# A change to a kernel

A Trainium2 kernel in Tile. Each change is traced through the code before it is run; then its result is given, and at the end why.

## The inputs

From the reference program:

~~~python
D_MODEL = 1024
BATCH = 1
SEQ = 1024
DEPTH = 2
CHUNK = 64
N_META = 16
N_MIXERS = 2
N_FOX = (DEPTH + 1) // 2
N_RWKV = DEPTH // 2
D_INNER = D_MODEL
FOX_HEAD_DIM = 64
FOX_HEADS = D_INNER // FOX_HEAD_DIM
Q_BLOCK = 128
FOX_IN = 4 * D_INNER + FOX_HEADS
RWKV_HEAD = 64
RWKV_HEADS = D_INNER // RWKV_HEAD
LORA_W = 64
LORA_A = 64
RWKV_IN = 4 * D_INNER + LORA_W + LORA_A
NORM_EPS = 1e-6
GN_EPS = 64e-5
DECAY_SCALE = math.exp(-0.5)
kernel_name = 'fox_rwkv7_meta_hybrid'
_drawn_inputs = setup_inputs
def setup_inputs(seed: int = 0) -> dict:
    key = jax.random.key(seed)
    ks = jax.random.split(key, 20)
    f32 = jnp.float32
    D = D_MODEL
    nrm = lambda kk, shape, s: jax.random.normal(kk, shape, f32) * s
    return {
        'x': nrm(ks[0], (BATCH, SEQ, D), 1.0),
        'meta_tokens': nrm(ks[1], (N_META, D), 1.0),
        'norm_pre': 1.0 + nrm(ks[2], (DEPTH, D), 0.02),
        'norm_post': 1.0 + nrm(ks[3], (DEPTH, D), 0.02),
        'fox_w_in': nrm(ks[4], (N_FOX, D, FOX_IN), D ** -0.5),
        'fox_b_f': jax.random.uniform(ks[5], (N_FOX, FOX_HEADS), f32, 1.0, 5.0),
        'fox_w_out': nrm(ks[6], (N_FOX, D_INNER, D), D_INNER ** -0.5),
        'rwkv_w_in': nrm(ks[7], (N_RWKV, D, RWKV_IN), D ** -0.5),
        'rwkv_mu': jax.random.uniform(ks[8], (N_RWKV, RWKV_IN), f32, 0.0, 1.0),
        'rwkv_w0': -0.5 + nrm(ks[9], (N_RWKV, D_INNER), 0.5),
        'rwkv_w_up': nrm(ks[10], (N_RWKV, LORA_W, D_INNER), 0.5 * LORA_W ** -0.5),
        'rwkv_a0': nrm(ks[11], (N_RWKV, D_INNER), 0.1),
        'rwkv_a_up': nrm(ks[12], (N_RWKV, LORA_A, D_INNER), 0.5 * LORA_A ** -0.5),
        'rwkv_k_k': 0.85 + nrm(ks[13], (N_RWKV, D_INNER), 0.05),
        'rwkv_k_a': 1.0 + nrm(ks[14], (N_RWKV, D_INNER), 0.05),
        'rwkv_r_k': nrm(ks[15], (N_RWKV, RWKV_HEADS, RWKV_HEAD), 0.1),
        'rwkv_ln_w': 1.0 + nrm(ks[16], (N_RWKV, D_INNER), 0.02),
        'rwkv_ln_b': nrm(ks[17], (N_RWKV, D_INNER), 0.02),
        'rwkv_w_out': nrm(ks[18], (N_RWKV, D_INNER, D), D_INNER ** -0.5),
    }
def setup_inputs(seed=0):
    import zlib
    import numpy as np
    out = dict(_drawn_inputs(seed))
    spreads = {}
    factors = {}
    for name, (base, spread) in spreads.items():
        noise = np.random.default_rng([zlib.crc32(name.encode()), seed]).standard_normal(out[name].shape)
        drawn = base * np.exp(spread * noise) if base else spread * noise
        out[name] = __import__('jax').numpy.asarray(drawn.astype(out[name].dtype))
    for name, factor in factors.items():
        out[name] = (out[name] * factor).astype(out[name].dtype)
    return out
~~~

## The kernel

This version passes the check below. Parts that the changes do not touch are left out, as marked.

~~~python
import math
from contextlib import ExitStack
import concourse.bass as bass
import concourse.tile as tile
from concourse import mybir
from concourse._compat import with_exitstack
from concourse.masks import make_identity
F32 = mybir.dt.float32
F32R = mybir.dt.float32r
AF = mybir.ActivationFunctionType
ALU = mybir.AluOpType
AX = mybir.AxisListType
PSUM = bass.MemoryType.PSUM
P = 128
D = 1024
KT = D // P
META = 16
SEQ = 1024
L = SEQ + META
NT = (L + P - 1) // P
LP = NT * P
NH = 16
HD = 64
NP = NH // 2
NORM_EPS = 1e-6
GN_EPS = 64e-5
DECAY = math.exp(-0.5)
NEG = -1.0e30
FCH = ((0, 384), (384, 384), (768, 272))
HV = ((0, 528, 48, ((0, 5), (5, 4))), (528, 512, 0, ((0, 4), (4, 4))))
MB = 5
MC = 9
LAG = 2
QCH = ((0, 256), (256, 256), (512, 256), (768, 272))
def drive(*streams):
    live = [[g, float(total), 0.0] for g, total in streams if g is not None]
    while live:
        live.sort(key=lambda s: s[2] / s[1])
        s = live[0]
        try:
            next(s[0])
            s[2] += 1
        except StopIteration:
            live.pop(0)
def seq(*gens):
    for g in gens:
        yield from g
def run(*gens):
    for _ in seq(*gens):
        pass
@with_exitstack
def fox_rwkv_kernel(
# ... lines 53 to 56 left out
    rwkv_k_a, rwkv_r_k, rwkv_ln_w, rwkv_ln_b, rwkv_w_out,
    out, dbg=None,
):
    nc = tc.nc
    pe, act, dve, pool, sp = nc.tensor, nc.scalar, nc.vector, nc.gpsimd, nc.sync
    dram = ctx.enter_context(tc.tile_pool(name="dram", bufs=1, space=bass.MemoryType.DRAM))
    h1_dram = dram.tile([L, D], F32, tag="h1", name="h1")
    zf_dram = dram.tile([NP, P, L], F32, tag="zf", name="zf")
    zr_dram = dram.tile([NP, P, SEQ], F32, tag="zr", name="zr")
    const = ctx.enter_context(tc.tile_pool(name="const", bufs=1, reuse_waits="tile"))
    ident = const.tile([P, P], F32, tag="ident", name="ident")
    make_identity(nc, ident)
    act.preload_act_table_set("natural_log_exp_and_others")
    eps_t = const.tile([P, 1], F32, tag="eps", name="eps")
    pool.memset(eps_t, NORM_EPS)
    ones = const.tile([P, P], F32, tag="ones", name="ones")
    pool.memset(ones, 1.0)
    zeros = const.tile([P, P], F32, tag="zeros", name="zeros")
    pool.memset(zeros, 0.0)
    wp = ctx.enter_context(tc.tile_pool(name="w", bufs=2, reuse_waits="tile"))
    def tok(i):
        return min(P, L - i * P)
    def rstd_of(pool_, ss, n, tag):
        r = pool_.tile([P, 1], F32, tag=tag, name=tag)
        act.activation(r[:n], ss[:n], AF.Ln, bias=eps_t[:n], scale=1.0 / D)
        act.activation(r[:n], r[:n], AF.Exp, scale=-0.5)
        return r
    def u_tile(tiles, banks, small, h, n, gB, parts):
        sq, un = tiles
        ss = small.tile([P, 1], F32, tag="ss", name="ss")
# ... lines 87 to 89 left out
        for half in range(2):
            pt = banks[half]()
            for j in range(4):
                k = half * 4 + j
                pe.transpose(pt[:, j, :n], un[:n, k * P : (k + 1) * P], ident[:n, :n])
            ks = slice(half * 4, half * 4 + 4)
            for a, b, dst in parts:
                hi, lo = dst(0, ks), dst(1, ks)
                act.activation(hi, pt[:, :, a:b], AF.Copy)
                dve.tensor_tensor(out=lo, in0=pt[:, :, a:b], in1=hi.bitcast(F32), op=ALU.subtract)
    def bcast_row(row_ap):
        return row_ap.partition_broadcast(P)
    def load_w(w_in, col, name):
        hi = wp.tile([P, KT, P], F32R, tag="whi", name="whi")
        lo = wp.tile([P, KT, P], F32R, tag="wlo", name="wlo")
        wv = w_in[0, :, col : col + P].rearrange("(k p) f -> p k f", p=P)
        for k0 in range(0, KT, 4):
            ks = slice(k0, k0 + 4)
            raw = wp.tile([P, 4, P], F32, tag="wraw", name="wraw")
            sp.dma_start(raw, wv[:, ks, :])
            act.activation(hi[:, ks, :], raw, AF.Copy)
            pool.tensor_tensor(out=lo[:, ks, :], in0=raw, in1=hi[:, ks, :].bitcast(F32), op=ALU.subtract)
        return hi, lo
    def proj_chunk(ps, w, u, cols, width):
        hi, lo = w
        n = 0
        for a, b in ((hi, u[0]), (hi, u[1]), (lo, u[0])):
            for k in range(KT):
                pe.matmul(ps[:, :width], a[:, k, :], b[:, k, cols : cols + width], start=n == 0, stop=n == 3 * KT - 1)
                n += 1
                if n % 6 == 0:
                    yield
    fx = ExitStack()
    fps = ctx.enter_context(ExitStack())
    pj = fps.enter_context(tc.tile_pool(name="fpj", bufs=2, space=PSUM, reuse_waits="tile"))
    pst = fps.enter_context(tc.tile_pool(name="fst", bufs=2, space=PSUM, reuse_waits="tile"))
    pmx = fps.enter_context(tc.tile_pool(name="fmx", bufs=1, space=PSUM, reuse_waits="tile"))
    pmisc = fps.enter_context(tc.tile_pool(name="fms", bufs=1, space=PSUM, reuse_waits="tile"))
    up = fx.enter_context(tc.tile_pool(name="u", bufs=1, reuse_waits="tile"))
    fset = fx.enter_context(tc.tile_pool(name="fset", bufs=1, reuse_waits="tile"))
    vp = fx.enter_context(tc.tile_pool(name="fv", bufs=3, reuse_waits="tile"))
    ep = fx.enter_context(tc.tile_pool(name="fe", bufs=LAG + 1, reuse_waits="tile"))
    sp2 = fx.enter_context(tc.tile_pool(name="fs", bufs=2, reuse_waits="tile"))
    uF = [up.tile([P, KT, L], F32R, tag=f"u{n}", name=f"u{n}") for n in ("hi", "lo")]
    NS = 4
    QX, QY, KX, KY = [None] * NS, [None] * NS, [None] * NS, [None] * NS
    def set_tile(nm, s, dt=F32R):
        return fset.tile([P, LP], dt, tag=f"{nm}{s}", name=f"{nm}{s}")
    rows2 = fset.tile([P, 1], F32, tag="rows2", name="rows2")
    pool.affine_select(out=rows2, in_=ones[:, 0:1], pattern=[[0, 1]], compare_op=ALU.is_ge, fill=0.0,
                       base=-66, channel_multiplier=1)
    cmask = fset.tile([P, P], F32, tag="cmask", name="cmask")
    pool.affine_select(out=cmask, in_=zeros, pattern=[[-1, P]], compare_op=ALU.is_ge, fill=NEG,
                       base=0, channel_multiplier=1)
    def head_set(s):
        QX[s], QY[s], KX[s], KY[s] = (set_tile(nm, s) for nm in ("qx", "qy", "kx", "ky"))
        act.activation(QX[s][64:68, :], ones[64:68, 0:1].to_broadcast([4, LP]), AF.Copy)
        dve.tensor_copy(KX[s][64:68, :], rows2[64:68, :].to_broadcast([4, LP]))
        dve.tensor_copy(QX[s][0:64, L:LP], zeros[0:64, : LP - L])
        dve.tensor_copy(KX[s][0:64, L:LP], zeros[0:64, : LP - L])
        dve.tensor_copy(KY[s][:, L:LP], zeros[:, : LP - L])
    gB = set_tile("ky", 3, F32)[:, :D]
    act.dma_start(gB, bcast_row(norm_pre[0]))
    for i in range(NT):
        n = tok(i)
        h = set_tile(("qx", "qy", "kx")[i % 3], 2, F32)[:, :D]
        if i == 0:
            sp.dma_start(h[:META], meta_tokens)
            sp.dma_start(h[META:P], x[0, 0 : P - META])
        else:
            sp.dma_start(h[:n], x[0, i * P - META : i * P - META + n])
        banks = (lambda: pst.tile([P, 4, P], F32, tag="st", name="tp"),
                 lambda: pmisc.tile([P, 4, P], F32, tag="pv", name="tp", bufs=2))
        tiles = (set_tile("ky", 2, F32)[:, :D], set_tile(("qx", "qy")[i % 2], 3, F32)[:, :D])
        u_tile(tiles, banks, sp2, h, n, gB, [(0, n, lambda q, ks, c=slice(i * P, i * P + n): uF[q][:, ks, c])])
    bf = fset.tile([NH, 1], F32, tag="bf", name="bf")
    act.dma_start(bf, fox_b_f[0].rearrange("(p o) -> p o", o=1))
    cb_dram = dram.tile([NH, 2, L], F32, tag="cb", name="cb")
    w = (wp.tile([P, KT, P], F32R, tag="whi", name="whi"), wp.tile([P, KT, P], F32R, tag="wlo", name="wlo"))
    wv = fox_w_in[0, :, 4 * D : 4 * D + NH].rearrange("(k p) f -> p k f", p=P)
    for k0 in range(0, KT, 4):
        ks = slice(k0, k0 + 4)
        raw = wp.tile([P, 4, P], F32, tag="wraw", name="wraw")
        pool.memset(raw, 0.0)
        sp.dma_start(raw[:, :, :NH], wv[:, ks, :])
        act.activation(w[0][:, ks, :], raw, AF.Copy)
        pool.tensor_tensor(out=w[1][:, ks, :], in0=raw, in1=w[0][:, ks, :].bitcast(F32), op=ALU.subtract)
    xb = vp.tile([P, NT, P], F32R, tag="vv", name="xb").rearrange("p a b -> p (a b)").bitcast(F32)[:NH, :L]
    for c0, cw in FCH:
        ps = pj.tile([P, 512], F32, tag="pj", name="pj")
        run(proj_chunk(ps, w, uF, c0, cw))
        dve.tensor_scalar(out=xb[:, c0 : c0 + cw], in0=ps[:NH, :cw], scalar1=bf, scalar2=None, op0=ALU.add)
    e = sp2.tile([P, L], F32, tag="zb", name="lf")[:NH, :]
    dve.scalar_tensor_tensor(out=e, in0=xb, scalar=-1.0, in1=xb, op0=ALU.mult, op1=ALU.min)
    act.activation(e, e, AF.Exp)
    act.activation(e, e, AF.Ln, bias=1.0)
    dve.tensor_scalar(out=xb, in0=xb, scalar1=0.0, scalar2=None, op0=ALU.min)
    dve.tensor_tensor(out=e, in0=e, in1=xb, op=ALU.subtract)
    one_r = sp2.tile([P, L], F32, tag="zb", name="one_r")[:NH, :]
    dve.memset(one_r, 1.0)
    dve.tensor_tensor_scan(out=xb, data0=one_r, data1=e, initial=0.0, op0=ALU.mult, op1=ALU.add)
    cbs = [vp.tile([P, NT, P], F32R, tag="vv", name="cb").rearrange("p a b -> p (a b)")[:NH, :L] for _ in range(2)]
    dve.tensor_copy(cbs[0], xb)
    dve.tensor_tensor(out=cbs[1], in0=xb, in1=cbs[0].bitcast(F32), op=ALU.subtract)
    for r in range(2):
        sp.dma_start(cb_dram[:, r, :], cbs[r].bitcast(F32))
    VV, ZB = {}, {}
    def proj_v(p):
        w = load_w(fox_w_in, 2 * D + p * P, "v")
        for hh in range(2):
            VV[2 * p + hh] = vp.tile([P, NT, P], F32R, tag="vv", name="vv")
        for c0, cw in FCH:
            ps = pj.tile([P, 512], F32, tag="pj", name="pj")
            yield from proj_chunk(ps, w, uF, c0, cw)
            vt = sp2.tile([P, 3 * P], F32, tag="vt", name="vt")
            if cw < 3 * P:
                pool.memset(vt[:, cw:], 0.0)
            act.activation(vt[:, :cw], ps[:, :cw], AF.Copy)
            pt = pj.tile([P, 4, P], F32, tag="pj", name="vtp")
            for j in range(3):
                pe.transpose(pt[:, j, :], vt[:, j * P : (j + 1) * P], ident)
            gs = slice(c0 // P, c0 // P + 3)
            for hh in range(2):
                vv = VV[2 * p + hh]
                src = pt[:, :3, hh * HD : (hh + 1) * HD]
                hi, lo = vv[:, gs, hh * HD : (hh + 1) * HD], vv[:, gs, HD - hh * HD : P - hh * HD]
                act.activation(hi, src, AF.Copy)
                dve.tensor_tensor(out=lo, in0=src, in1=hi.bitcast(F32), op=ALU.subtract)
    def proj_g(p):
        w = load_w(fox_w_in, 3 * D + p * P, "g")
        for c0, cw in FCH:
            ps = pj.tile([P, 512], F32, tag="pj", name="pj")
            yield from proj_chunk(ps, w, uF, c0, cw)
            s = sp2.tile([P, 3 * P], F32, tag="sg", name="sg")[:, :cw]
            act.activation(s, ps[:, :cw], AF.Exp, scale=-1.0)
            act.activation(s, s, AF.Ln, bias=1.0)
            act.activation(s, s, AF.Exp, scale=-1.0)
            dve.tensor_tensor(out=s, in0=ps[:, :cw], in1=s, op=ALU.mult)
            pool.tensor_tensor(out=s, in0=s, in1=ZB[p][:, c0 : c0 + cw], op=ALU.mult)
            sp.dma_start(zf_dram[p, :, c0 : c0 + cw], s)
    def proj_k(p):
        sets = [(2 * p + hh) % NS for hh in range(2)]
        w = load_w(fox_w_in, D + p * P, "k")
        for c0, cw in FCH:
            ps = pj.tile([P, 512], F32, tag="pj", name="pj")
            yield from proj_chunk(ps, w, uF, c0, cw)
            c = slice(c0, c0 + cw)
            for hh, s in enumerate(sets):
                src = ps[hh * HD : (hh + 1) * HD, :cw]
                act.activation(KX[s][0:64, c], src, AF.Copy)
                act.activation(KY[s][64:128, c], src, AF.Copy)
                dve.tensor_tensor(out=KY[s][0:64, c], in0=src, in1=KX[s][0:64, c].bitcast(F32), op=ALU.subtract)
        for hh, s in enumerate(sets):
            sp.dma_start(KX[s][64:66, :L].bitcast(F32), cb_dram[2 * p + hh])
    def proj_q(p):
        sets = [(2 * p + hh) % NS for hh in range(2)]
        w = load_w(fox_w_in, p * P, "q")
        for c0, cw in FCH:
            ps = pj.tile([P, 512], F32, tag="pj", name="pj")
            yield from proj_chunk(ps, w, uF, c0, cw)
            c = slice(c0, c0 + cw)
            for hh, s in enumerate(sets):
                src = ps[hh * HD : (hh + 1) * HD, :cw]
                act.activation(QX[s][0:64, c], src, AF.Copy, scale=0.125)
                act.activation(QY[s][0:64, c], src, AF.Copy, scale=0.125)
                dve.scalar_tensor_tensor(out=QY[s][64:128, c], in0=src, scalar=0.125,
                                         in1=QX[s][0:64, c].bitcast(F32), op0=ALU.mult, op1=ALU.subtract)
    def head_max(h):
        s = h % NS
        qx, kx = QX[s], KX[s]
        off = sp2.tile([P, 3, NT], F32, tag="off", name="off")
        mx = sp2.tile([P, NT], F32, tag="mx", name="mx")
        junk = sp2.tile([P, P], F32, tag="jk", name="jk")
        for qt in range(NT):
            wd = min(L, (qt + 1) * P)
            d0 = qt * P
            lhs = qx[0:66, d0 : d0 + P]
            for j, n0 in enumerate(range(0, wd, 512)):
                n1 = min(wd, n0 + 512)
                ps = pmx.tile([P, 512], F32, tag="mx", name="psmx")
                pe.matmul(ps[:, : n1 - n0], lhs, kx[0:66, n0:n1], start=True, stop=True)
                o1 = min(n1, d0) - n0
                if o1:
                    dve.tensor_reduce(out=off[:, j, qt : qt + 1], in_=ps[:, :o1], axis=AX.X, op=ALU.max)
                if n1 > d0:
                    dw = wd - d0
                    dve.tensor_tensor_reduce(out=junk[:, :dw], in0=ps[:, o1 : o1 + dw], in1=cmask[:, :dw], scale=1.0,
                                             scalar=off[:, j, qt : qt + 1] if o1 else -3.0e38,
                                             op0=ALU.add, op1=ALU.max, accum_out=mx[:, qt : qt + 1])
                yield
        dve.tensor_tensor(out=mx[:, 4:], in0=mx[:, 4:], in1=off[:, 0, 4:], op=ALU.max)
        dve.tensor_tensor(out=mx[:, 8:], in0=mx[:, 8:], in1=off[:, 1, 8:], op=ALU.max)
        pt = pmx.tile([P, 512], F32, tag="mx", name="pmt")
        pe.transpose(pt[:NT, :P], mx, ident)
        mr = sp2.tile([NT, 2, P], F32R, tag="mr", name="mr")
        act.activation(mr[:, 0, :], pt[:NT, :P], AF.Copy, scale=-1.0)
        dve.scalar_tensor_tensor(out=mr[:, 1, :], in0=pt[:NT, :P], scalar=-1.0, in1=mr[:, 0, :].bitcast(F32),
                                 op0=ALU.mult, op1=ALU.subtract)
        for r in range(2):
            sp.dma_start(qx[66 + r : 67 + r, :].bitcast(F32), mr[:, r, :].bitcast(F32))
    def head_main(h):
        s = h % NS
        p, hh = divmod(h, 2)
        qx, qy, kx, ky = QX[s], QY[s], KX[s], KY[s]
        if hh == 0:
            ZB[p] = sp2.tile([P, L], F32, tag="zb", name="zb")
        r0 = hh * HD
        rs = slice(r0, r0 + HD)
        os_ = slice(HD - r0, P - r0)
        def scores(c, kt):
            q0, qw = c["q0"], c["qw"]
            kn = min(P, L - kt * P)
            o = max(0, kt * P - q0)
            w = qw - o
            cs = slice(q0 + o, q0 + qw)
            ks = slice(kt * P, kt * P + P)
            ps = pst.tile([P, 512], F32, tag="st", name="st")
            pe.matmul(ps[:, :w], ky[:, ks], qy[:, cs], start=True, stop=False)
            pe.matmul(ps[:, :w], kx[0:68, ks], qx[0:68, cs], start=False, stop=True)
            if kt == 0:
                c["acc"] = sp2.tile([P, 272], F32, tag="acc", name="acc")
            acc = c["acc"]
            ex = ep.tile([P, 272], F32, tag="ex", name="ex") if kt else acc
            eh = ep.tile([P, 272], F32R, tag="eh", name="eh")
            el = ep.tile([P, 272], F32R, tag="el", name="el")
            act.activation(ex[:kn, :w], ps[:kn, :w], AF.Exp)
            if kt * P < q0:
                act.activation(eh[:kn, :w], ex[:kn, :w], AF.Copy)
            else:
                dw = min(P, w)
                pool.affine_select(out=ex[:kn, :dw], in_=ex[:kn, :dw], pattern=[[1, dw]],
                                   compare_op=ALU.is_ge, fill=0.0, base=0, channel_multiplier=-1)
                dve.tensor_copy(eh[:kn, :w], ex[:kn, :w])
            dve.tensor_tensor(out=el[:kn, :w], in0=ex[:kn, :w], in1=eh[:kn, :w].bitcast(F32), op=ALU.subtract)
            if kt:
                pool.tensor_tensor(out=acc[:kn, o:qw], in0=acc[:kn, o:qw], in1=ex[:kn, :w], op=ALU.add)
            return eh, el, kn, o, w
        def values(c, kt, eh, el, kn, o, w):
            q0, qw, nk = c["q0"], c["qw"], c["nk"]
            if kt == 0:
                c["po"] = pmisc.tile([P, 512], F32, tag="pv", name="pv", bufs=2)
            po = c["po"]
            for n, e in enumerate((eh, el)):
                pe.matmul(po[:, o:qw], VV[h][:kn, kt, :], e[:kn, :w],
                          start=kt == 0 and n == 0, stop=kt == nk - 1 and n == 1)
        def finish(c):
            q0, qw, po = c["q0"], c["qw"], c["po"]
            pl = pmisc.tile([P, 512], F32, tag="ms", name="ms")
            pe.matmul(pl[:, :qw], ones, c["acc"][:, :qw], start=True, stop=True)
            rl = sp2.tile([P, 272], F32, tag="rl", name="rl")
            act.activation(rl[rs, :qw], pl[rs, :qw], AF.Ln)
            act.activation(rl[rs, :qw], rl[rs, :qw], AF.Exp, scale=-1.0)
            ol = sp2.tile([P, 272], F32, tag="ol", name="ol")
            act.activation(ol[rs, :qw], po[os_, :qw], AF.Copy)
            dve.tensor_tensor(out=ol[rs, :qw], in0=po[rs, :qw], in1=ol[rs, :qw], op=ALU.add)
            dve.tensor_tensor(out=ZB[p][rs, q0 : q0 + qw], in0=ol[rs, :qw], in1=rl[rs, :qw], op=ALU.mult)
        late = []
        for q0, qw in QCH:
            c = dict(q0=q0, qw=qw, nk=min(NT, (q0 + qw + P - 1) // P))
            for kt in range(c["nk"]):
                r = scores(c, kt)
                late.append(lambda c=c, kt=kt, r=r: values(c, kt, *r))
                if kt == c["nk"] - 1:
                    late[-1] = lambda c=c, kt=kt, r=r: (values(c, kt, *r), finish(c))
                if len(late) > LAG:
                    late.pop(0)()
                yield
        for f in late:
            f()
# ... lines 359 to 361 left out
    MAIN, MAX, PROJ = 21, 14, 12
    drive((head_max(0), MAX), (proj_v(0), PROJ))
    head_set(2)
    head_set(3)
    for p in range(NP):
        last = p == NP - 1
        a = (seq(proj_k(p + 1), proj_q(p + 1)), 2 * PROJ) if not last else (proj_g(p - 1), PROJ)
        drive((head_main(2 * p), MAIN), (head_max(2 * p + 1), MAX), a)
        if last:
            drive((head_main(2 * p + 1), MAIN), (proj_g(p), PROJ))
        else:
            b = (seq(proj_v(p + 1), proj_g(p - 1)), 2 * PROJ) if p else (proj_v(p + 1), PROJ)
            drive((head_main(2 * p + 1), MAIN), (head_max(2 * p + 2), MAX), b)
    fx.close()
    upool = ctx.enter_context(tc.tile_pool(name="ur", bufs=1, side="right", reuse_waits="tile"))
    UW = HV[0][1] + 2
    uR = [upool.tile([P, KT, UW], F32R, tag=f"r{n}", name=f"r{n}") for n in ("hi", "lo")]
    T1 = HV[1][0] - 1
    u2_dram = dram.tile([2, P, KT, L - T1], F32, tag="u2", name="u2")
    for t in uR:
        dve.tensor_copy(t[:, :, 0:1], zeros[:, :KT].rearrange("p (k o) -> p k o", o=1))
    def load_wo(wo, raw_of, src):
        whi = wo.tile([P, KT, D], F32R, tag="whi", name="wohi")
        wlo = wo.tile([P, KT, D], F32R, tag="wlo", name="wolo")
        for k in range(KT):
            raw = raw_of()
            sp.dma_start(raw, src[k * P : (k + 1) * P, :])
            act.activation(whi[:, k, :], raw, AF.Copy)
            dve.tensor_tensor(out=wlo[:, k, :], in0=raw, in1=whi[:, k, :].bitcast(F32), op=ALU.subtract)
        return whi, wlo
    def out_proj(halves, zhi, zlo, whi, wlo):
        for half, ps in enumerate(halves):
            cs = slice(half * 512, half * 512 + 512)
            m = 0
            for a, b in ((zhi, whi), (zhi, wlo), (zlo, whi)):
                for k in range(KT):
                    pe.matmul(ps, a[:, k, :], b[:, k, cs], start=m == 0, stop=m == 3 * KT - 1)
                    m += 1
    def post_norm(small, halves, jk, h, n, gpost):
        ss = small.tile([P, 2], F32, tag="ss2", name="ss2")
        for half, ps in enumerate(halves):
            act.activation(jk[:n, :512], ps[:n], AF.Square, accum_out=ss[:n, half : half + 1])
        dve.tensor_tensor(out=ss[:n, 0:1], in0=ss[:n, 0:1], in1=ss[:n, 1:2], op=ALU.add)
        r = rstd_of(small, ss[:, 0:1], n, "rstd2")
        for half, ps in enumerate(halves):
            cs = slice(half * 512, half * 512 + 512)
            dve.scalar_tensor_tensor(out=jk[:n, cs], in0=ps[:n], scalar=r[:n], in1=gpost[:n, cs], op0=ALU.mult, op1=ALU.mult)
        pool.tensor_tensor(out=h[:n], in0=h[:n], in1=jk[:n], op=ALU.add)
    with ExitStack() as fo:
        wo = fo.enter_context(tc.tile_pool(name="wo", bufs=1, reuse_waits="tile"))
        t2 = fo.enter_context(tc.tile_pool(name="t2", bufs=2, reuse_waits="tile"))
        whi, wlo = load_wo(wo, lambda: t2.tile([P, D], F32, tag="wor", name="wor"), fox_w_out[0])
        gpost = wo.tile([P, D], F32, tag="gpost", name="gpost")
        act.dma_start(gpost, bcast_row(norm_post[0]))
        gpre = wo.tile([P, D], F32, tag="gpre", name="gpre")
        act.dma_start(gpre, bcast_row(norm_pre[1]))
        for i in range(NT):
            n = tok(i)
            z = t2.tile([P, KT, P], F32, tag="z2", name="z2")
            if n < P:
                pool.memset(z, 0.0)
            sp.dma_start(z[:, :, :n], zf_dram[:, :, i * P : i * P + n].rearrange("k p t -> p k t"))
            h = t2.tile([P, D], F32, tag="h2", name="h2")
            if i == 0:
                sp.dma_start(h[:META], meta_tokens)
                sp.dma_start(h[META:P], x[0, 0 : P - META])
            else:
                sp.dma_start(h[:n], x[0, i * P - META : i * P - META + n])
            zhi = t2.tile([P, KT, P], F32R, tag="zhi", name="zhi")
            zlo = t2.tile([P, KT, P], F32R, tag="zlo", name="zlo")
            act.activation(zhi, z, AF.Copy)
            dve.tensor_tensor(out=zlo, in0=z, in1=zhi.bitcast(F32), op=ALU.subtract)
            if i % 2:
                halves = [pmisc.tile([P, 512], F32, tag="pv", name="pm", bufs=2) for _ in range(2)]
            else:
                halves = [pj.tile([P, 512], F32, tag="pj", name="pm") for _ in range(2)]
            out_proj(halves, zhi, zlo, whi, wlo)
            jk = t2.tile([P, D], F32, tag="junk", name="junk")
            post_norm(t2, halves, jk, h, n, gpost)
            sp.dma_start(h1_dram[i * P : i * P + n, :], h[:n])
            t0, t1 = i * P, i * P + n
            parts = []
            if t0 <= HV[0][1]:
                e = min(t1, HV[0][1] + 1)
                parts.append((0, e - t0, lambda q, ks, c=slice(t0 + 1, e + 1): uR[q][:, ks, c]))
            if t1 > T1:
                f = max(t0, T1)
                us = [t2.tile([P, KT, P], F32R, tag=f"us{q}", name=f"us{q}") for q in range(2)]
                parts.append((f - t0, n, lambda q, ks, us=us, w=t1 - f: us[q][:, ks, :w]))
            banks = [lambda: pst.tile([P, 4, P], F32, tag="st", name="tp")] * 2
            u_tile((jk, t2.tile([P, D], F32, tag="un", name="un")), banks, t2, h, n, gpre, parts)
            if t1 > T1:
                for q in range(2):
                    sp.dma_start(u2_dram[q, :, :, f - T1 : t1 - T1], us[q][:, :, : t1 - f].bitcast(F32))
    fps.close()
    drp = ctx.enter_context(tc.tile_pool(name="drp", bufs=2, space=bass.MemoryType.DRAM))
    with ExitStack() as rx:
        rc = rx.enter_context(tc.tile_pool(name="rc", bufs=1, reuse_waits="tile"))
        r1 = rx.enter_context(tc.tile_pool(name="r1", bufs=1, reuse_waits="tile"))
        r2 = rx.enter_context(tc.tile_pool(name="r2", bufs=2, reuse_waits="tile"))
        rb = rx.enter_context(tc.tile_pool(name="rb", bufs=6, reuse_waits="tile"))
        rr = rx.enter_context(tc.tile_pool(name="rr", bufs=3, reuse_waits="tile"))
        pj = rx.enter_context(tc.tile_pool(name="rpj", bufs=2, space=PSUM, reuse_waits="tile"))
        psc = rx.enter_context(tc.tile_pool(name="rsc", bufs=1, space=PSUM, reuse_waits="tile"))
        pch = rx.enter_context(tc.tile_pool(name="rch", bufs=1, space=PSUM, reuse_waits="tile"))
        A, B = slice(0, 64), slice(64, 128)
        hsl = (A, B)
        vrow = r1.tile([P, 256], F32, tag="pr", name="vrow")[:, :P]
        off = {}
        n = 0
        for nm, t, cnt in (("mu", rwkv_mu, 33), ("w0", rwkv_w0, 8), ("a0", rwkv_a0, 8), ("kk", rwkv_k_k, 8),
                           ("ka", rwkv_k_a, 8), ("rk", rwkv_r_k, 8), ("lw", rwkv_ln_w, 8), ("lb", rwkv_ln_b, 8)):
            src = t[0] if nm != "rk" else t[0].rearrange("h d -> (h d)")
            act.dma_start(vrow[n : n + cnt, :], src.rearrange("(t p) -> t p", p=P))
            off[nm] = n
            n += cnt
        pv = psc.tile([P, 512], F32, tag="sc0", name="sc0")
        pe.transpose(pv[:, :n], vrow[:n, :], ident[:n, :n])
        vec = rc.tile([P, n], F32, tag="vec", name="vec")
        dve.tensor_copy(vec, pv[:, :n])
        omu = rc.tile([P, 33], F32, tag="omu", name="omu")
        dve.tensor_scalar(out=vec[:, 24:32], in0=vec[:, 24:32], scalar1=0.5, scalar2=None, op0=ALU.mult)
        dve.tensor_scalar(out=omu, in0=vec[:, 0:33], scalar1=-1.0, scalar2=1.0, op0=ALU.mult, op1=ALU.add)
        dve.tensor_scalar(out=omu[:, 24:32], in0=vec[:, 24:32], scalar1=-1.0, scalar2=0.5, op0=ALU.mult, op1=ALU.add)
        for nm in ("w0", "a0", "ka"):
            o = off[nm]
            dve.tensor_scalar(out=vec[:, o : o + 8], in0=vec[:, o : o + 8], scalar1=0.5, scalar2=None, op0=ALU.mult)
        oka = rc.tile([P, 8], F32, tag="oka", name="oka")
        dve.tensor_scalar(out=oka, in0=vec[:, off["ka"] : off["ka"] + 8], scalar1=-1.0, scalar2=1.0, op0=ALU.mult, op1=ALU.add)
        def col(nm, p):
            return vec[:, off[nm] + p : off[nm] + p + 1]
        m_le = rc.tile([P, HD], F32, tag="mle", name="mle")
        m_lt = rc.tile([P, HD], F32, tag="mlt", name="mlt")
        bsum = rc.tile([P, P], F32, tag="bsum", name="bsum")
        cent = rc.tile([P, P], F32, tag="cent", name="cent")
        pool.memset(bsum, 0.0)
        for hs in hsl:
            pool.memset(bsum[hs, hs], 1.0)
            for m, bs in ((m_le, 0), (m_lt, -1)):
                pool.affine_select(out=m[hs], in_=ones[hs, :HD], pattern=[[1, HD]], compare_op=ALU.is_ge, fill=0.0,
                                   base=bs, channel_multiplier=-1)
        dve.scalar_tensor_tensor(out=cent, in0=bsum, scalar=-1.0 / HD, in1=ident, op0=ALU.mult, op1=ALU.add)
        bs2 = rc.tile([P, 2], F32, tag="bs2", name="bs2")
        dve.tensor_copy(bs2[:, 0:1], bsum[:, 0:1])
        dve.tensor_copy(bs2[:, 1:2], bsum[:, HD : HD + 1])
        nhalf = rc.tile([P, 8], F32, tag="nhalf", name="nhalf")
        pool.memset(nhalf, -0.5)
        rst = rc.tile([P, MB, HD], F32, tag="rst", name="rst")
        pool.memset(rst, 1.0)
        pool.memset(rst[:, :, 0:1], 0.0)
        ML = MC * HD
        TW = rc.tile([P, ML], F32R, tag="TW", name="TW")
        TA = rc.tile([P, ML], F32R, tag="TA", name="TA")
        rS = rc.tile([P, 2, ML], F32, tag="rS", name="rS")
        vSs = [rc.tile([P, 2, ML], F32, tag=f"vS{n}", name=f"vS{n}") for n in range(2)]
        Es = [rc.tile([P, 2, ML], F32, tag=f"E{n}", name=f"E{n}") for n in range(2)]
        G = rc.tile([P, 2, ML], F32, tag="G", name="G")
        LTs = [rc.tile([P, 4 * MC, HD], F32, tag=f"LT{n}", name=f"LT{n}") for n in range(2)]
        for t in LTs:
            pool.memset(t[32:64, :, 0:32], 0.0)
        Sst = rc.tile([P, NP, HD], F32, tag="Sst", name="Sst")
        pool.memset(Sst, 0.0)
        def span(v, b):
            t0, n, pad, blocks = HV[v]
            c0, m = blocks[b]
            lo = pad if b == 0 else 0
            return c0 * HD, m * HD, lo, c0 * HD + lo - pad
        def mix(v, b, ps, j, dst):
            _, bw, lo, _ = span(v, b)
            nt = bw - lo
            tmp = r2.tile([P, MB * HD], F32, tag="mt", name="mt")
            act.activation(tmp[:, :nt], ps[:, 0:nt], AF.Identity, scale=vec[:, j : j + 1])
            dve.scalar_tensor_tensor(out=dst, in0=ps[:, 1 : nt + 1], scalar=omu[:, j : j + 1], in1=tmp[:, :nt],
                                     op0=ALU.mult, op1=ALU.add)
        def r_proj(v, b, w):
            _, bw, lo, u0 = span(v, b)
            ps = pj.tile([P, 512], F32, tag="pj", name="pj")
            run(proj_chunk(ps, w, uR, u0, bw - lo + 2))
            return ps
        def r_lora(v):
# ... lines 542 to 545 left out
            for b in range(2):
# ... lines 547 to 549 left out
                lw = r2.tile([P, MB * HD], F32, tag="ks", name="ks")
                mix(v, b, ps, 32, lw[:, :nt])
                th = r2.tile([P, MB * HD], F32, tag="tw", name="tw")
                act.activation(th[0:64, :nt], lw[0:64, :nt], AF.Tanh)
                cs = slice(c0 + lo, c0 + bw)
                act.activation(TW[0:64, cs], th[0:64, :nt], AF.Copy)
                dve.tensor_tensor(out=TW[64:128, cs], in0=th[0:64, :nt], in1=TW[0:64, cs].bitcast(F32), op=ALU.subtract)
                act.activation(TA[64:128, cs], lw[64:128, :nt], AF.Copy)
                dve.tensor_tensor(out=TA[0:64, cs], in0=lw[64:128, :nt], in1=TA[64:128, cs].bitcast(F32), op=ALU.subtract)
        def r_stage1(s):
# ... lines 560 to 562 left out
            s["gam"] = r2.tile([P, 2, MC], F32, tag="gam", name="gam")
            s["ssd"] = drp.tile([4, MC * HD], F32, tag="ssd", name="ssd")
            pad = HV[v][2]
            for i in range(2):
# ... lines 567 to 576 left out
                for nm, t in (("wu", rwkv_w_up), ("au", rwkv_a_up)):
                    raw = r1.tile([P, P], F32, tag="luraw", name="luraw")
                    for hs in hsl:
                        sp.dma_start(raw[hs, :], t[0, :, p * P : (p + 1) * P])
                    hi = r1.tile([P, P], F32R, tag=nm + "h", name=nm + "h")
                    lo_ = r1.tile([P, P], F32R, tag=nm + "l", name=nm + "l")
# ... lines 583 to 591 left out
        def r_kblock(s, i, p, b, ps, lws):
# ... lines 593 to 597 left out
            F = lambda t: t.rearrange("p c t -> p (c t)")[:, :bw]
            kS = r2.tile([P, MB, HD], F32, tag="ks", name="ks")
# ... lines 600 to 603 left out
            for nm, (hi, lo_), T, half in (("tw", lws[0], TW, A), ("ta", lws[1], TA, B)):
                ps = psc.tile([P, 512], F32, tag="sc0" if half is A else "sc1", name="sc0")
                pe.matmul(ps[:, :bw], hi, T[:, cs], start=True, stop=False)
                pe.matmul(ps[:, :bw], lo_[half], T[half, cs], start=False, stop=True)
                t = r2.tile([P, MB, HD], F32, tag=nm, name=nm)
# ... lines 609 to 612 left out
            gi = r1.tile([P, MB, HD], F32, tag="gi", name="gi")
            dve.tensor_tensor_scan(out=F(gi), data0=F(rst), data1=F(thw), initial=0.0, op0=ALU.mult, op1=ALU.add)
            g65 = r1.tile([P, MB, HD + 1], F32, tag="g65", name="g65")
# ... lines 616 to 619 left out
            kk = r1.tile([P, MB, HD], F32, tag="kk", name="kk")
            dve.tensor_scalar(out=F(kk), in0=F(kS), scalar1=col("kk", p), scalar2=None, op0=ALU.mult)
            act.activation(F(thw), F(kk), AF.Square)
            ps = psc.tile([P, 512], F32, tag="sc0", name="sc0")
            pe.matmul(ps[:2, :bw], bs2, F(thw), start=True, stop=True)
            ssr = r1.tile([2, MB * HD], F32, tag="ssr", name="ssr")
            act.activation(ssr[:, :bw], ps[:2, :bw], AF.Copy)
            act.dma_start(s["ssd"][2 * i : 2 * i + 2, cs], ssr[:, :bw])
            AR = rb.tile([P, MB, 3, HD], F32, tag="AR", name="AR")
            PQ = rb.tile([P, MB, 2, HD], F32, tag="PQ", name="PQ")
            BK = rb.tile([P, MB, 2, HD], F32, tag="BK", name="BK")
# ... lines 631 to 636 left out
            kf = r1.tile([P, MB, HD], F32, tag="kf", name="kf")
# ... lines 638 to 644 left out
            ps = psc.tile([P, 512], F32, tag="sc1", name="sc1")
            pe.matmul(ps[:, :bw], bsum, rS[:, i, cs], start=True, stop=True)
            E = s["E"][:, i, cs]
            dve.tensor_tensor(out=E, in0=ps[:, :bw], in1=s["vS"][:, i, cs], op=ALU.mult)
            pool.tensor_scalar(out=E, in0=E, scalar1=col("lb", p), scalar2=None, op0=ALU.add)
            for j0 in range(0, nck, 4):
                m = min(4, nck - j0)
                js = slice(j0, j0 + m)
                pss = [psc.tile([P, 4, 2, HD], F32, tag=f"sc{hh}", name=f"sc{hh}") for hh in range(2)]
# ... lines 654 to 664 left out
        def r_invert(s):
            nu = 4 * s["nck"]
            NU = 2 * nu
            LT = s["LT"]
            ltd = drp.tile([64, 4 * MC, HD], F32, tag="ltd", name="ltd")
            act.dma_start(ltd[:, :nu, :], LT[64:128, :nu, :])
            lu = r1.tile([P, 4 * MC, 32], F32, tag="lu", name="lu")[:NU, :32, :]
            g = r1.tile([P, 32], F32, tag="g", name="g")[:NU]
# ... lines 673 to 682 left out
            tu = r1.tile([P, 32, 32], F32, tag="tu", name="tu")[:NU]
            pr = r1.tile([P, 256], F32, tag="pr", name="pr")[:NU]
# ... lines 685 to 694 left out
            ttd = drp.tile([8 * MC, 32, 32], F32, tag="ttd", name="ttd")
# ... lines 696 to 700 left out
            tg = r1.tile([P, 4 * MC, 32], F32, tag="lu", name="tg")
# ... lines 702 to 704 left out
            for u0 in range(0, nu, 16):
                m = min(16, nu - u0)
                ps = pch.tile([P, 16, 32], F32, tag=f"ch{n % 2}", name=f"mg{n % 2}")
# ... lines 708 to 711 left out
            for u0 in range(0, nu, 16):
                m = min(16, nu - u0)
                ps = pch.tile([P, 16, 32], F32, tag=f"ch{n % 2}", name=f"mg{n % 2}")
# ... lines 715 to 718 left out
        def r_stage2(s):
            v, q = s["v"], s["q"]
            for i in range(2):
                p = 2 * q + i
                w = load_w(rwkv_w_in, 3 * D + p * P, "g")
                for b in range(2):
# ... lines 725 to 728 left out
                    th = r2.tile([P, MB * HD], F32, tag="mt", name="mt")
# ... lines 730 to 732 left out
        def r_prep(s, i, c):
            m = min(2, s["nck"] - c)
            t = rr.tile([P, 2, 4, HD], F32, tag="rhs", name="rhs")
            w3 = rr.tile([P, 2, 2, HD], F32, tag="w3", name="w3")
            pv = pch.tile([P, 8, HD], F32, tag="vt", name="vt")
# ... lines 738 to 747 left out
        def r_scan(s):
# ... lines 749 to 757 left out
            for c in range(nck):
                e = c % 2
                lastc = c == nck - 1
                if not (v == 0 and c == 0) and y0 is None:
                    y0 = c
                    Y = pch.tile([P, 2, 4, HD], F32, tag="Y", name="Y")
                for i in range(2):
# ... lines 765 to 767 left out
                    S = (t[A, 3, :], t[B, 2, :])
                    ps = pch.tile([P, 8, HD], F32, tag=f"ch{i}", name=f"ch{i}")
                    zs = r1.tile([64, 2, HD], F32, tag=f"zs{i}", name=f"zs{i}")
# ... lines 771 to 778 left out
                    if not (lastc and v == 1):
                        sg = r1.tile([P, HD], F32, tag=f"Sg{i}", name=f"Sg{i}")
# ... lines 781 to 801 left out
        def r_fin(s, c0, Y):
            y = r2.tile([P, 2, 4, HD], F32, tag="y", name="y")
            act.activation(y, Y, AF.Copy)
            var = r2.tile([P, 8], F32, tag="va", name="va")
            yv = y.rearrange("p i c d -> p (i c) d")
            z = [r1.tile([P, 4, HD], F32, tag=f"z{i}", name=f"z{i}") for i in range(2)]
# ... lines 808 to 816 left out
            for i in range(2):
                p = 2 * s["q"] + i
                pt = pch.tile([P, 4, 2, HD], F32, tag="vt", name="vt")
# ... lines 820 to 846 left out
    with ExitStack() as ro:
        wo = ro.enter_context(tc.tile_pool(name="rwo", bufs=1, reuse_waits="tile"))
        wr = ro.enter_context(tc.tile_pool(name="rwr", bufs=2, reuse_waits="tile"))
        t2 = ro.enter_context(tc.tile_pool(name="rt2", bufs=2, reuse_waits="tile"))
        pm = ro.enter_context(tc.tile_pool(name="rpm", bufs=2, space=PSUM, reuse_waits="tile"))
        act.preload_act_table_set("natural_log_exp_and_others")
        whi = wo.tile([P, KT, D], F32R, tag="whi", name="wohi")
        wlo = wo.tile([P, KT, D], F32R, tag="wlo", name="wolo")
        for k in range(KT):
            raw = wr.tile([P, D], F32, tag="wor", name="wor")
# ... lines 857 to 859 left out
        gpost = wo.tile([P, D], F32, tag="gpost", name="gpost")
        act.dma_start(gpost, bcast_row(norm_post[1]))
        for i in range(SEQ // P):
            z = t2.tile([P, KT, P], F32, tag="z2", name="z2")
            sp.dma_start(z, zr_dram[:, :, i * P : (i + 1) * P].rearrange("k p t -> p k t"))
            h = t2.tile([P, D], F32, tag="h2", name="h2")
            sp.dma_start(h, h1_dram[META + i * P : META + (i + 1) * P, :])
            zhi = t2.tile([P, KT, P], F32R, tag="zhi", name="zhi")
            zlo = t2.tile([P, KT, P], F32R, tag="zlo", name="zlo")
            act.activation(zhi, z, AF.Copy)
            dve.tensor_tensor(out=zlo, in0=z, in1=zhi.bitcast(F32), op=ALU.subtract)
            ps = pm.tile([P, D], F32, tag="pm", name="pm")
# ... lines 872 to 878 left out
            jk = t2.tile([P, D], F32, tag="junk", name="junk")
            ss = t2.tile([P, 1], F32, tag="ss", name="ss")
# ... lines 881 to 885 left out
_INS = ['x', 'meta_tokens', 'norm_pre', 'norm_post', 'fox_w_in', 'fox_b_f', 'fox_w_out', 'rwkv_w_in', 'rwkv_mu',
        'rwkv_w0', 'rwkv_w_up', 'rwkv_a0', 'rwkv_a_up', 'rwkv_k_k', 'rwkv_k_a', 'rwkv_r_k', 'rwkv_ln_w',
        'rwkv_ln_b', 'rwkv_w_out']
_OUTS = [((1, 1024, 1024), 'float32')]
def kernel(**inputs):
# ... lines 891 to 897 left out
    for name in _INS:
        a = _np.ascontiguousarray(inputs[name])
        arrays[f"in_{name}_dram"] = a
        args.append(nc.dram_tensor(f"in_{name}_dram", a.shape, _mybir.dt.from_np(a.dtype), kind="ExternalInput").ap())
    for i, (shape, dtype) in enumerate(_OUTS):
        dt = _mybir.dt.from_np(_np.dtype(dtype))
        args.append(nc.dram_tensor(f"out_{i}_dram", shape, dt, kind="ExternalOutput").ap())
# ... lines 905 to 910 left out
~~~

## The check

Each version is built for the chip and then run in the instruction-level simulator with its race detector on. The run must end, and the outputs must be finite and agree with the reference within bounds. A version can fail by a data race, a semaphore race, a deadlock, NaN or inf, wrong values, a read of memory that it has not written, or a refusal by the build. The simulator fills memory that was never written with NaN and refuses most reads of bytes that still belong to an earlier tile. Tile gives a tile its slot at its first write; tiles of one tag take their slots in the order in which the code first writes them, while other ready work may be reordered; a deadlock over slots is found when the kernel is built. The race detector takes semaphore waits and drains, with what follows from them, as order. Queue order serves between TensorE's matmuls and transposes, except in the row-tile case below; on another engine it does not order a compute instruction's write after an earlier compute instruction's read, whatever the distance. It also counts as data races, when nothing orders them, two engines on one PSUM bank and 32-partition quadrant, reads included; two matmuls from different row tiles of one tiling mode into one bank and quadrant; and two Pool instructions in which different Q7 cores both read or both write the same 16 partitions, the cores being counted from each operand's start partition. A wait on an engine's compute instruction covers its earlier compute instructions. Most reads of SBUF or PSUM bytes last written under another tensor's name are refused, padding included.

## Change 1, to the kernel above

~~~diff
--- before.py
+++ after.py
@@ -198,23 +198,31 @@
         w = load_w(fox_w_in, 2 * D + p * P, "v")
         for hh in range(2):
             VV[2 * p + hh] = vp.tile([P, NT, P], F32R, tag="vv", name="vv")
+        pend = []
         for c0, cw in FCH:
             ps = pj.tile([P, 512], F32, tag="pj", name="pj")
-            yield from proj_chunk(ps, w, uF, c0, cw)
+            for n, _ in enumerate(proj_chunk(ps, w, uF, c0, cw)):
+                if n == 1 and pend:
+                    pend.pop(0)()
+                yield
             vt = sp2.tile([P, 3 * P], F32, tag="vt", name="vt")
             if cw < 3 * P:
                 pool.memset(vt[:, cw:], 0.0)
             act.activation(vt[:, :cw], ps[:, :cw], AF.Copy)
-            pt = pj.tile([P, 4, P], F32, tag="pj", name="vtp")
-            for j in range(3):
-                pe.transpose(pt[:, j, :], vt[:, j * P : (j + 1) * P], ident)
-            gs = slice(c0 // P, c0 // P + 3)
-            for hh in range(2):
-                vv = VV[2 * p + hh]
-                src = pt[:, :3, hh * HD : (hh + 1) * HD]
-                hi, lo = vv[:, gs, hh * HD : (hh + 1) * HD], vv[:, gs, HD - hh * HD : P - hh * HD]
-                act.activation(hi, src, AF.Copy)
-                dve.tensor_tensor(out=lo, in0=src, in1=hi.bitcast(F32), op=ALU.subtract)
+            def turn(vt=vt, c0=c0):
+                pt = pj.tile([P, 4, P], F32, tag="pj", name="vtp")
+                for j in range(3):
+                    pe.transpose(pt[:, j, :], vt[:, j * P : (j + 1) * P], ident)
+                gs = slice(c0 // P, c0 // P + 3)
+                for hh in range(2):
+                    vv = VV[2 * p + hh]
+                    src = pt[:, :3, hh * HD : (hh + 1) * HD]
+                    hi, lo = vv[:, gs, hh * HD : (hh + 1) * HD], vv[:, gs, HD - hh * HD : P - hh * HD]
+                    act.activation(hi, src, AF.Copy)
+                    dve.tensor_tensor(out=lo, in0=src, in1=hi.bitcast(F32), op=ALU.subtract)
+            pend.append(turn)
+        yield
+        pend.pop(0)()
     def proj_g(p):
         w = load_w(fox_w_in, 3 * D + p * P, "g")
         for c0, cw in FCH:
@@ -279,6 +287,7 @@
                 yield
         dve.tensor_tensor(out=mx[:, 4:], in0=mx[:, 4:], in1=off[:, 0, 4:], op=ALU.max)
         dve.tensor_tensor(out=mx[:, 8:], in0=mx[:, 8:], in1=off[:, 1, 8:], op=ALU.max)
+        yield
         pt = pmx.tile([P, 512], F32, tag="mx", name="pmt")
         pe.transpose(pt[:NT, :P], mx, ident)
         mr = sp2.tile([NT, 2, P], F32R, tag="mr", name="mr")
@@ -343,23 +352,30 @@
             act.activation(ol[rs, :qw], po[os_, :qw], AF.Copy)
             dve.tensor_tensor(out=ol[rs, :qw], in0=po[rs, :qw], in1=ol[rs, :qw], op=ALU.add)
             dve.tensor_tensor(out=ZB[p][rs, q0 : q0 + qw], in0=ol[rs, :qw], in1=rl[rs, :qw], op=ALU.mult)
-        late = []
+        late, ends, done = [], [], []
+        def advance():
+            if ends and len(done) >= ends[0][0]:
+                finish(ends.pop(0)[1])
+            if late:
+                late.pop(0)()
+            done.append(0)
         for q0, qw in QCH:
             c = dict(q0=q0, qw=qw, nk=min(NT, (q0 + qw + P - 1) // P))
             for kt in range(c["nk"]):
                 r = scores(c, kt)
                 late.append(lambda c=c, kt=kt, r=r: values(c, kt, *r))
                 if kt == c["nk"] - 1:
-                    late[-1] = lambda c=c, kt=kt, r=r: (values(c, kt, *r), finish(c))
+                    ends.append((len(done) + len(late) + 1, c))
                 if len(late) > LAG:
-                    late.pop(0)()
+                    advance()
                 yield
-        for f in late:
-            f()
+        while late or ends:
+            advance()
+            yield
     head_set(0)
     head_set(1)
     run(proj_k(0), proj_q(0))
-    MAIN, MAX, PROJ = 21, 14, 12
+    MAIN, MAX, PROJ = 21 + LAG, 15, 72 // 6
     drive((head_max(0), MAX), (proj_v(0), PROJ))
     head_set(2)
     head_set(3)
~~~

### Trace

1. The diff, hunk by hunk.
- `proj_v`: the transposes and the `vv` writes move into `turn`, queued in `pend`. It is called at `n == 1` of the next chunk's projection, and the last one after an extra `yield`. Touches tags `pj` (PSUM, bufs=2), `vt` (bufs=2) and `vv` (bufs=3).
- `head_max`: one extra `yield` before `pmt`. Touches tag `mx` of `pmx`.
- `head_main`: `finish(c)` leaves the lambda and is called from `advance()` by the threshold in `ends`. The tail drains with yields. Touches `acc`, `po` (`pv`, bufs=2), `ms`, `rl`, `ol` and `ZB`.
- Constants: MAIN 21 becomes 23, MAX 14 becomes 15, PROJ stays 12 (72 // 6).

2. `proj_v`, slots. `proj_chunk` has 24 matmuls and yields every 6, so 4 yields (n = 0..3). Chunk 0 runs with `pend` empty, then writes `vt0` and queues `turn`. In chunk 1, `ps1` is first written by matmul 0 and `turn` runs after matmul 11. The `pj` order is ps0, ps1, pt0, ps2, pt1, pt2. Can pt0 get a slot while ps1 is open? ps0's last reader is the copy `act.activation(vt[:, :cw], ps[:, :cw], AF.Copy)`, emitted before. So pt0 takes ps0's bank. Each tile is 2 KiB, a whole bank, and the skill page PSUM says that a first matmul clears bits over one bank only, so the transposes do not touch ps1's sum.

3. `proj_v`, names. `turn` binds `vt` and `c0` as defaults; `p` is the generator's own argument. `vt` tiles: vt0 is read by turn 0 before vt1 is written, so two slots suffice. `VV[2p]` and `VV[2p+1]` are still first written in that order. The final `pend.pop(0)()` runs before StopIteration, and `drive` exhausts every stream, so group 6..8 of `vv` exists before `head_main(2p)` begins.

4. `head_max`. After the added `yield`, `pt` is the next tile of tag `mx`, with bufs=1. Only one `head_max` is live per `drive`, and nothing else uses `pmx`, so first-write order is unchanged.

5. `head_main`, when `finish` now runs. QCH gives nk = 2, 4, 6, 9: 21 score steps, numbered s = 0..20, with chunk-final items at i = 1, 5, 11, 20. Advances start at s=2, where `len(late)` first exceeds LAG, so step s enters `advance` with `len(done)` = s−2. When item i is queued, `len(done) + len(late)` = i+1, so the threshold is i+2. It is met at s = i+4. Thus `finish` for chunk 0 is at s=5 (6th `next`), chunk 1 at s=9 (10th), chunk 2 at s=15 (16th). In the tail: done=19 pops item 19, done=20 pops item 20, done=21 has 21 < 22 and does nothing, done=22 finishes chunk 3. That is the 25th `next`, so there are 25 yields against MAIN = 23.

6. Slots under the later `finish`. `acc`: chunk 2 first writes at s=6, after chunk 0's finish at 5; chunk 3 at s=12, after chunk 1's at 9. `po`: chunk 2's first value is item 6 at s=8, after 5; chunk 3's is item 12 at s=14, after 9. `eh`/`el` with 3 slots: item s−3 is popped in step s−1, before the scores of step s. No slot cycle shows here.

7. Who reads `ZB` while `head_main` is still running? For p < 7, `proj_g(p - 1)` reads the previous pair's tile, finished in an earlier `drive`. For the last pair the call is `drive((head_main(2 * p + 1), MAIN), (proj_g(p), PROJ))`: head 15 writes rows 64..127 of `ZB[7]` while `proj_g(7)` reads all 128 rows in `pool.tensor_tensor(out=s, in0=s, in1=ZB[p][:, c0 : c0 + cw], op=ALU.mult)`. Only the emission order that `drive` produces puts the write first, since dependencies are recorded as the code emits instructions.

8. That order before the change. `proj_g` reads columns 0..383 on its 5th `next`, at count 4, ratio 4/12 = 1/3. Chunk 1's `finish` (columns 256..511) was on the 8th `next` of `head_main` (item 5 popped at s=7), at count 7, ratio 7/21 = 1/3. Leading up: main 6/21 = 0.286, proj 3/12 = 0.25, so proj goes to 1/3; main is then smallest and goes to 7/21. The list is [main, proj], the sort is stable, and main runs first on the tie. The end is the same: 20/21 against 11/12, then a tie at 1.0 with main in front. So the old weights just held.

9. That order after the change. Chunk 1's `finish` is on main's 10th `next`, taken at count 9, ratio 9/23 = 0.391. Proj's 5th `next` is taken at 4/12 = 0.333. With proj at count 4, main goes while its ratio is below: 7/23 = 0.304 lets main run its 8th; then 8/23 = 0.348 exceeds 0.333 and proj runs its 5th. At that point chunk 0 is finished (6th), chunk 1 is not.

10. What bytes are read there? Columns 256..383 of rows 64..127 of `ZB[7]`. Head 14 wrote only rows 0..63 (`rs` with r0 = 0), and head 15 has written rows 64..127 only for columns 0..255. `ZB[7]` is a fresh `zb` tile made at `hh == 0`, with no fill. Tag `zb` has bufs=2, so its slot held `ZB[5]`. The read therefore meets bytes nobody wrote under the name `ZB[7]`, still `ZB[5]`'s. The write emitted later can only be ordered after this read, so no schedule repairs it.

11. The remaining `proj_g` reads. The second, columns 384..767, is at 8/12 = 0.667; chunk 2's finish at 15/23 = 0.652 comes first. The third, columns 768..1039, is at 12/12 = 1.0, while chunk 3's finish is at 24/23 = 1.043, so it also precedes its write.

12. Weighing. The `proj_v` and `head_max` hunks and the PSUM and SBUF slots hold. The delayed `finish`, against weight 23, lets `proj_g(7)` read half of its `ZB` rows before head 15 writes them, whatever the scheduler does, since the emission order is fixed Python. The simulator would refuse that read of stale bytes before any value could be compared. The expected failure is a read of memory not written under that tile. The left-out lines do not bear on it.

Verdict before the run: it reads memory that it has not written, or goes out of bounds (chance of passing: 4 in 100).

### Result

The version read memory that it had not written, or went out of bounds.

~~~text
RuntimeError: Attempt to read data for sbuf tensor zb_8831 (id: 1325) accessed memory that's potentially conflicting with
  - zb_6525 (line 304, id: 975)
~~~

## Trying a fix

Steps 9 and 10 found it: zb_8831 is likely ZB[7], and zb_6525, made at line 304, `ZB[p] = sp2.tile(...)`, likely ZB[5]. A repair must tie each `proj_g` read to both heads' finished columns; an explicit gate does that, where another weight only moves the coincidence.

~~~diff
--- before.py
+++ after.py
@@ -194,5 +194,5 @@
     for r in range(2):
         sp.dma_start(cb_dram[:, r, :], cbs[r].bitcast(F32))
-    VV, ZB = {}, {}
+    VV, ZB, ZC = {}, {}, {}
     def proj_v(p):
         w = load_w(fox_w_in, 2 * D + p * P, "v")
@@ -229,4 +229,6 @@
             ps = pj.tile([P, 512], F32, tag="pj", name="pj")
             yield from proj_chunk(ps, w, uF, c0, cw)
+            while min(ZC.get(2 * p, 0), ZC.get(2 * p + 1, 0)) < c0 + cw:
+                yield
             s = sp2.tile([P, 3 * P], F32, tag="sg", name="sg")[:, :cw]
             act.activation(s, ps[:, :cw], AF.Exp, scale=-1.0)
@@ -353,4 +355,5 @@
             dve.tensor_tensor(out=ol[rs, :qw], in0=po[rs, :qw], in1=ol[rs, :qw], op=ALU.add)
             dve.tensor_tensor(out=ZB[p][rs, q0 : q0 + qw], in0=ol[rs, :qw], in1=rl[rs, :qw], op=ALU.mult)
+            ZC[h] = q0 + qw
         late, ends, done = [], [], []
         def advance():
~~~

The first read now waits for column 512, so proj_g(7) yields once at count 4 and resumes at 5/12, after the finish at 9/23. The later reads come at 9/12 and 13/12, after 15/23 and 24/23. Earlier pairs are already complete, so no gate spins forever. A waiting proj_g holds one `pj` bank that nobody else needs in that drive. What remains is a second fault hidden behind the late read; the slot orders recount cleanly. Chance of passing: 90 in 100.

The patched version passed the check.

The pass confirms that both late reads are cured: the gate holds each `proj_g` read until the columns it needs are written, with `finish`, its delay and the weights kept. It gives up one slot of interleaving, the extra `yield` at count 4. "A repair must tie each `proj_g` read to both heads' finished columns" asks too much: head 14 ends in the `drive` before, so head 15 alone needed it, and the earlier pairs' gates never wait. The patched version was not run on a chip.

## Why change 1 failed

The check refuses most reads of bytes that still belong to another tile, this one included. Tile records dependencies as the code emits instructions, so a write emitted after the read can only follow it. Before the change these lines were protected by a tie: the write of columns 256..511 stood at 7/21, the read at 4/12, and the stable sort gave main the turn. A chip would be harmed too: the code gates the projection with stale rows and stores the result to `zf_dram`.

The trace in hindsight. Step 9 decided it, with step 10 naming the unwritten bytes. The recount agrees on 25 yields, on `finish` at s = 5, 9 and 15, and on the old ties at 1/3 and 1.0.

The result settles that a `zb` read met an earlier `zb` tile. It does not show step 11's second late read, columns 768..1039 at 12/12 before the write at 24/23, which was not run on its own. The patched version lacks both, since each read waits for its columns. No step rested on left-out lines.

To carry over. When a change moves a write or a read inside one of several interleaved generators, or alters their yields or weights, recompute the emission position of each write against every read of the same tile in the other streams, ties included.
